# A change to a kernel

A Trainium2 kernel in raw Bass. Each change is traced through the code before it is run; then its result is given, and at the end why.

## The inputs

From the reference program:

~~~python
D_MODEL = 1024
BATCH = 1
SEQ = 1024
DEPTH = 1
DEC_BATCH = 8
DEC_SEQ = 16
PAST_LEN = 256
CHUNK = 64
W_A = D_MODEL // 2
DK = 128
DV = 128
H_A = W_A // DK
W_B = D_MODEL // 2
N_BLK_B = 8
BLK_W_B = W_B // N_BLK_B
CONV_W = 4
RG_C = 8.0
MIX_W = W_A + W_B
IN_COLS = 4 * W_A + 2 * W_B
PEER_HEADS = 8
N_SUBKEYS = 128
N_EXPERTS = N_SUBKEYS * N_SUBKEYS
PEER_TOPK = 16
PEER_DQ = 256
PEER_DHALF = PEER_DQ // 2
PEER_BLOCK = 256
PLE_DIM = 256
EPS = 1e-6
kernel_name = "hgrn2_rglru_peer_streaming_step"
_drawn_inputs = setup_inputs
def setup_inputs(seed: int = 0) -> dict:
    key = jax.random.key(seed)
    ks = jax.random.split(key, 32)
    def nrm(k, shape, s):
        return jax.random.normal(k, shape, jnp.float32) * s
    a0 = jax.random.uniform(ks[13], (DEPTH, W_B), jnp.float32, minval=0.9, maxval=0.999)
    s0 = a0 ** (1.0 / RG_C)
    lam = jnp.log(s0) - jnp.log1p(-s0)
    return {
        "x_prompt": nrm(ks[0], (BATCH, SEQ, D_MODEL), 1.0),
        "x_sample": nrm(ks[1], (DEC_BATCH, DEC_SEQ, D_MODEL), 1.0),
        "state_hgrn": nrm(ks[2], (DEPTH, DEC_BATCH, H_A, DK, DV), 0.5),
        "state_rglru": nrm(ks[3], (DEPTH, DEC_BATCH, W_B), 0.5),
        "state_conv": nrm(ks[4], (DEPTH, DEC_BATCH, CONV_W - 1, W_B), 1.0),
        "p_prompt": nrm(ks[5], (DEPTH, BATCH, SEQ, PLE_DIM), 1.0),
        "p_sample": nrm(ks[6], (DEPTH, DEC_BATCH, DEC_SEQ, PLE_DIM), 1.0),
        "g_mix": 1.0 + nrm(ks[7], (DEPTH, D_MODEL), 0.02),
        "w_in": nrm(ks[8], (DEPTH, D_MODEL, IN_COLS), D_MODEL ** -0.5),
        "lower_bounds": nrm(ks[9], (DEPTH + 1, W_A), 0.1),
        "g_hgrn_norm": 1.0 + nrm(ks[10], (DEPTH, W_A), 0.02),
        "conv_w": nrm(ks[11], (DEPTH, CONV_W, W_B), CONV_W ** -0.5),
        "conv_b": nrm(ks[12], (DEPTH, W_B), 0.01),
        "w_rg_a": nrm(ks[14], (DEPTH, N_BLK_B, BLK_W_B, BLK_W_B), BLK_W_B ** -0.5),
        "b_rg_a": nrm(ks[15], (DEPTH, W_B), 0.01),
        "w_rg_x": nrm(ks[16], (DEPTH, N_BLK_B, BLK_W_B, BLK_W_B), BLK_W_B ** -0.5),
        "b_rg_x": nrm(ks[17], (DEPTH, W_B), 0.01),
        "lambda_rg": lam,
        "w_out": nrm(ks[18], (DEPTH, MIX_W, D_MODEL), MIX_W ** -0.5),
        "g_ffn": 1.0 + nrm(ks[19], (DEPTH, D_MODEL), 0.02),
        "w_peer_q": nrm(ks[20], (DEPTH, D_MODEL, PEER_HEADS * PEER_DQ), D_MODEL ** -0.5),
        "peer_keys": nrm(ks[21], (DEPTH, PEER_HEADS, 2, N_SUBKEYS, PEER_DHALF), PEER_DHALF ** -0.5),
        "peer_u": nrm(ks[22], (DEPTH, N_EXPERTS, D_MODEL), D_MODEL ** -0.5),
        "peer_v": nrm(ks[23], (DEPTH, N_EXPERTS, D_MODEL), PEER_HEADS ** -0.5),
        "g_ple": 1.0 + nrm(ks[24], (DEPTH, D_MODEL), 0.02),
        "w_ple_gate": nrm(ks[25], (DEPTH, D_MODEL, D_MODEL), D_MODEL ** -0.5),
        "w_ple": nrm(ks[26], (DEPTH, PLE_DIM, D_MODEL), PLE_DIM ** -0.5),
        "g_final": 1.0 + nrm(ks[27], (D_MODEL,), 0.02),
    }
def setup_inputs(seed=0):
    import zlib
    import numpy as np
    out = dict(_drawn_inputs(seed))
    spreads = {}
    factors = {'g_hgrn_norm': 3.636,
     'b_rg_a': 22.591,
     'b_rg_x': 8.0,
     'g_ple': 200.0,
     'g_final': 30.2,
     'g_ffn': 3.744}
    for name, (base, spread) in spreads.items():
        noise = np.random.default_rng([zlib.crc32(name.encode()), seed]).standard_normal(out[name].shape)
        drawn = base * np.exp(spread * noise) if base else spread * noise
        out[name] = __import__('jax').numpy.asarray(drawn.astype(out[name].dtype))
    for name, factor in factors.items():
        out[name] = (out[name] * factor).astype(out[name].dtype)
    return out
~~~

## The kernel

This version passes the check below. Parts that the changes do not touch are left out, as marked.

~~~python
import numpy as np
from contextlib import ExitStack
import concourse.bass as bass
from concourse import mybir
F32 = mybir.dt.float32
F32R = mybir.dt.float32r
F16 = mybir.dt.float16
U32 = mybir.dt.uint32
I32 = mybir.dt.int32
ALU = mybir.AluOpType
ACT = mybir.ActivationFunctionType
AX = mybir.AxisListType
D = 1024
KC = D // 128
SEQ, DB, DS = 1024, 8, 16
T = SEQ + DB * DS
NT = T // 128
NPT = SEQ // 128
# ... lines 19 to 22 left out
PH = 8
K = 16
# ... lines 25 to 33 left out
class Order:
    def __init__(self, eng, sem, per=None, i=0, before=0):
        self.eng, self.sem, self.per, self.i, self.n = eng, sem, per, i, 0
        self.before = before
    def did(self, ins):
        ins.then_inc(self.sem, 1)
        self.n += 1
        return self.value()
    def value(self):
        return self.n if self.per is None else self.i * self.per + (self.before + self.n)
    def settle(self):
        self.eng.wait_ge(self.sem, self.value())
    def close(self):
        assert self.per is None or self.n == self.per, (self.n, self.per)
class Program:
    def __init__(self, nc, a, out, ctx):
        self.nc, self.a, self.out, self.ctx = nc, a, out, ctx
        self.h = ctx.enter_context(nc.sbuf_tensor("h", [128, NT, D], F32))
        self.ident = ctx.enter_context(nc.sbuf_tensor("ident", [128, 128], F32))
        self.apart = None
def wait_apart(e, P, sem, value):
    e.wait_ge(sem, value)
# ... lines 56 to 58 left out
def load_and_constants(P):
    nc, a = P.nc, P.a
    zeroed, made = (P.ctx.enter_context(nc.semaphore(x)) for x in ("ident_zeroed", "ident_made"))
    P.h_in = [P.ctx.enter_context(nc.semaphore(f"h_in{i}")) for i in range(NT // 3)]
    P.apart = P.ctx.enter_context(nc.semaphore("apart"))
    with nc.Block() as block:
# ... lines 65 to 70 left out
        def _(e):
            nc.gpsimd.memset(P.ident[:], 0.0).then_inc(zeroed, 1)
# ... lines 73 to 80 left out
def norm_transpose(P, name, gain, xhi, xlo, blocks=False, beside=None, loading=False, plain=None):
    nc = P.nc
    with ExitStack() as ctx:
        sb = lambda n, s, d=F32: ctx.enter_context(nc.sbuf_tensor(f"{name}_{n}", s, d))
# ... lines 85 to 93 left out
        with nc.Block() as block:
# ... lines 95 to 123 left out
            def _(e):
                def mean(i):
                    e.wait_ge(squared, i * 3 + 3)
                    s3 = stat[:, i * 3:i * 3 + 3]
                    nc.vector.tensor_scalar(s3, s3, 1.0 / D, EPS, ALU.mult, ALU.add).then_inc(mean_ready, 1)
# ... lines 129 to 175 left out
NPAR = CW + 4
class ChannelParameters:
    def __init__(self, P):
        nc, self.P = P.nc, P
        sb = lambda n, shape: P.ctx.enter_context(nc.sbuf_tensor(n, shape, F32))
        self.par = sb("par", [128, 4, NPAR])
        self.lbraw = sb("lbraw", [128, 2, 4])
        self.tmp = sb("par_tmp", [128, 6, 4])
        self.par_in, self.par_ready, self.act_par, self.dve_par = (
            P.ctx.enter_context(nc.semaphore(n)) for n in ("par_in", "par_ready", "act_par", "dve_par"))
    def load(self, e):
        nc, a, par, lbraw, par_in = self.P.nc, self.P.a, self.par, self.lbraw, self.par_in
        with nc.allow_non_contiguous_dma(reason="small per-channel vectors"):
            for j, v in ((GN, a["g_hgrn_norm"]), (CB, a["conv_b"]), (BA, a["b_rg_a"]), (BX, a["b_rg_x"]),
                         (SP8, a["lambda_rg"])):
                e.dma_start(par[:, :, j], v[0].rearrange("(i p) -> p i", p=128)).then_inc(par_in, 16)
# ... lines 192 to 197 left out
    def scalar(self, e):
# ... lines 199 to 203 left out
        nc.scalar.activation(tmp[:, 5], tmp[:, 4], ACT.Ln).then_inc(act_par, 1)
    def vector(self, e):
        nc, par, lbraw, tmp = self.P.nc, self.par, self.lbraw, self.tmp
# ... lines 207 to 209 left out
        def link(ins):
            o.did(ins)
            o.settle()
# ... lines 213 to 217 left out
        v.tensor_tensor(tmp[:, 3], tmp[:, 3], par[:, :, SP8], ALU.max).then_inc(dve_par, 1)
# ... lines 219 to 223 left out
        v.tensor_scalar(tmp[:, 4], tmp[:, 3], 1.0, None, ALU.add).then_inc(dve_par, 1)
        e.wait_ge(act_par, 3)
        link(v.tensor_scalar(tmp[:, 0], tmp[:, 4], 1.0, None, ALU.is_equal))
        link(v.scalar_tensor_tensor(out=tmp[:, 1], in0=tmp[:, 4], scalar=-1.0, in1=tmp[:, 0],
                                    op0=ALU.add, op1=ALU.add))
# ... lines 229 to 236 left out
class InputWeights:
# ... lines 238 to 241 left out
    def load(self, e, n, u):
        e.dma_start(self.raw[:, u], self.w_v[:, :, bass.ds(n * 128, 128)]).then_inc(self.w_in[u], 16)
# ... lines 244 to 330 left out
def mixers(P, z_dram, cat):
    nc, a, out = P.nc, P.a, P.out
    with ExitStack() as ctx:
        def sb(n, shape, d=F32):
            return ctx.enter_context(nc.sbuf_tensor(f"mx_{n}", shape, d))
        used = []
# ... lines 337 to 350 stand in the diff
        vmask = sb("vmask", [128, DB, 128])
        qdz = sb("qdz", [128, DB * (128 + DS)])
        wg = sb("wg", [128, 2, 128])
        rows_in = sb("rows_in", [128, 128])
        cols_out = sb("cols_out", [128, 128])
        rows_out = sb("rows_out", [36, 128])
        mask_p = sb("mask_p", [128, 128])
        mask_s = sb("mask_s", [128, 128])
# ... lines 359 to 365 stand in the diff
        ps_kd = flat[:, 1536:1536 + T].rearrange("p (t c) -> p t c", c=128)
        ps_ds = flat[:, 0:2048].rearrange("p (c n) -> p c n", n=128)
# ... lines 368 to 374 stand in the diff
            return x.rearrange("p (c n) -> p c n", n=n)
        consts, in_f, in_q, in_v, in_g, in_y, in_x, in_s, in_rows, in_wg = map(s, (
            "consts", "in_f", "in_q", "in_v", "in_g", "in_y", "in_x", "in_s", "in_rows", "in_wg"))
# ... lines 378 to 397 stand in the diff
        def load_rows(e, i):
            cols = bass.ds(i * 128, 128)
            e.dma_start(rows_in[0:24, :], a["state_conv"][0, :, :, cols].rearrange("b j c -> (b j) c")
                        ).then_inc(in_rows, 16)
            e.dma_start(rows_in[24:32, :], a["state_rglru"][0, :, cols]).then_inc(in_rows, 16)
        def load_wg(e, i):
            for w, src in ((0, a["w_rg_a"]), (1, a["w_rg_x"])):
                for q in range(2):
                    e.dma_start(wg[64 * q:64 * q + 64, w, 64 * q:64 * q + 64],
                                src[0, bass.ds(i * 2 + q, 1)].rearrange("a c d -> c (a d)")).then_inc(in_wg, 16)
        with nc.Block() as block:
            @block.sync
# ... lines 410 to 415 stand in the diff
                for m, value in ((mask_p, 1.0), (mask_s, 1.0), (bmask, 1.0), (scan_mask, 1.0), (att, 0.0), (qdz, 0.0),
# ... lines 417 to 423 stand in the diff
                                                  pattern=[[1, 128]], channel_multiplier=-1))
                for m, pat in ((bmask[:], [[-DS, DB]]),):
                    o.did(nc.gpsimd.affine_select(out=m, in_=m, compare_op=ALU.is_ge, fill=0.0, base=0,
                                                  pattern=pat, channel_multiplier=1))
                o.did(nc.gpsimd.memset(scan_mask[:, 0:SEQ].rearrange("p (c n) -> p c n", n=CH)[:, :, 0:1], 0.0))
                o.did(nc.gpsimd.memset(scan_mask[:, SEQ:T].rearrange("p (c n) -> p c n", n=DS)[:, :, 0:1], 0.0))
                o.settle()
                o.did(nc.gpsimd.memset(mask_p[0:CH, CH:128], 0.0))
                o.did(nc.gpsimd.affine_select(out=mask_s[:].rearrange("p (b r) -> p b r", r=DS),
                                              in_=mask_s[:].rearrange("p (b r) -> p b r", r=DS),
                                              compare_op=ALU.is_ge, fill=0.0, base=0,
                                              pattern=[[-DS, DB], [0, DS]], channel_multiplier=1))
                o.did(nc.gpsimd.affine_select(out=bmask[:], in_=bmask[:], compare_op=ALU.is_ge, fill=0.0,
                                              base=DS - 1, pattern=[[DS, DB]], channel_multiplier=-1))
                o.settle()
# ... lines 439 to 449 stand in the diff
            def _(e):
                nc.sync.sem_inc(stored, NSTORE * 16)
                def unit(i, more):
                    cols = bass.ds(i * 128, 128)
                    if more:
                        e.wait_ge(state_t, i + 1)
                        load_rows(e, i + 1)
                        e.wait_ge(v_t, i + 1)
                        load_v(e, i + 1)
                        e.wait_ge(gates, i + 1)
                        load_wg(e, i + 1)
                        e.wait_ge(kdec_ready, i + 1)
                        load_f(e, i + 1)
                        load_g(e, i + 1)
                    e.wait_ge(st_ready, i + 1)
                    e.dma_start(out["hgrn_p"][0, 0, bass.ds(i, 1)].rearrange("a d v -> d (a v)"),
                                states[:, NCH]).then_inc(stored, 16)
                    e.wait_ge(sn_ready, i + 1)
                    e.dma_start(out["hgrn_s"][0, :, bass.ds(i, 1)].rearrange("b a d v -> d (b a) v"),
# ... lines 469 to 478 stand in the diff
                    e.dma_start(out["conv_p"][0, 0, :, cols], rows_out[0:3, :]).then_inc(stored, 16)
                    e.dma_start(out["conv_s"][0, :, :, cols].rearrange("b j c -> (b j) c"),
                                rows_out[3:27, :]).then_inc(stored, 16)
                    e.dma_start(out["rglru_p"][0, :, cols], rows_out[27:28, :]).then_inc(stored, 16)
# ... lines 483 to 513 stand in the diff
                        f(dst[:].rearrange("p (n w) -> p n w", w=NW), gps[:, at:at + 3, 0:NW], ACT.Sigmoid,
                          bias=cur[:, bias:bias + 1]).then_inc(done, 1)
                    e.wait_ge(sig_r, i + 1)
                    e.wait_ge(exp_cum, i * 2 + 2)
                    f(sf[:], r[:], ACT.Tanh, scale=cur[:, SP8:SP8 + 1]).then_inc(exp_a, 1)
                    e.wait_ge(exp_a, i * 2 + 1)
# ... lines 520 to 547 stand in the diff
                                         cur[:, CB:CB + 1], ALU.mult, ALU.add))
                    e.wait_ge(sig_f, i + 1)
                    v.tensor_scalar(sf[:], sf[:], cur[:, LB1:LB1 + 1], cur[:, LB:LB + 1],
                                    ALU.mult, ALU.add).then_inc(f_ready, 1)
                    e.wait_ge(f_ready, i + 1)
                    link(v.tensor_scalar(zf[:], sf[:], -1.0, 1.0, ALU.mult, ALU.add))
                    for j in range(1, 4):
                        tap = cur[:, CW + j:CW + j + 1]
                        link(v.scalar_tensor_tensor(out=xc[:, PROMPT], in0=xp[:, j:j + SEQ], scalar=tap,
                                                    in1=xc[:, PROMPT], op0=ALU.mult, op1=ALU.add))
                        ins = v.scalar_tensor_tensor(out=by(xc[:, SAMPLE], DS), in0=xs[:, :, j:j + DS], scalar=tap,
                                                     in1=by(xc[:, SAMPLE], DS), op0=ALU.mult, op1=ALU.add)
                        if j < 3:
                            link(ins)
# ... lines 562 to 567 stand in the diff
                    for cols, n in ((PROMPT, CH), (SAMPLE, DS)):
                        c = by(sf[:, cols], n)
                        ins = v.tensor_tensor(by(cum[:, cols], n), c[:, :, n - 1:n].broadcast_to(list(c.shape)), c,
                                              ALU.subtract)
                        if n == DS:
                            ins.then_inc(dl_ready, 1)
# ... lines 574 to 584 stand in the diff
                    o.settle()
                    v.tensor_copy(by(qdz[:], 128 + DS)[:, :, 0:DS], by(zq[:, SAMPLE], DS)).then_inc(qdz_ready, 1)
                    e.wait_ge(v_tok, i + 1)
                    for b in range(DB):
                        ins = v.tensor_scalar(vmask[:, b], vtok[:, NPT], bmask[:, b:b + 1], None, ALU.mult)
                    ins.then_inc(vmask_ready, 1)
                    wait_apart(e, P, att_sum, i + 1)
                    v.copy_predicated(att[:, 0:NPT], mask_p[:].bitcast(I32).rearrange("p (a n) -> p a n", a=1)
                                      .broadcast_to([128, NPT, 128]), ps_att[:, 0:NPT])
                    v.copy_predicated(att[:, NPT], mask_s[:].bitcast(I32), ps_att[:, NPT]).then_inc(att_ready, 1)
                    e.wait_ge(kdec_t, i + 1)
                    v.tensor_copy(kdtok[:], ps_kd).then_inc(kdec_tok, 1)
                    e.wait_ge(exp_a, i * 2 + 2)
                    link(v.tensor_tensor(cum[:], r[:], r[:], ALU.mult))
# ... lines 599 to 605 stand in the diff
                        if c % (NCH // 2) == 0:
                            e.wait_ge(ds_ready, i * 2 + c // (NCH // 2) + 1)
                        ins = v.scalar_tensor_tensor(out=states[:, c + 1], in0=states[:, c], scalar=e1[:, at:at + 1],
                                                     in1=ds_of(c), op0=ALU.mult, op1=ALU.add)
                        if c < NCH - 1:
                            link(ins)
                        else:
                            ins.then_inc(st_ready, 1)
                    e.wait_ge(dss_ready, i + 1)
                    e.wait_ge(in_s, (i + 1) * 16)
                    for b in range(DB):
                        at = SEQ + (b + 1) * DS - 1
                        ins = v.scalar_tensor_tensor(out=snew[:, b], in0=s0[:, b], scalar=e1[:, at:at + 1],
# ... lines 619 to 659 stand in the diff
                    last.then_inc(v_t, 1)
                    e.wait_ge(in_wg, (i + 1) * 64)
                    e.wait_ge(xc_ready, i + 1)
# ... lines 663 to 667 left out
                    last.then_inc(gates, 1)
# ... lines 669 to 681 left out
                    for c in range(NCH):
                        t, half = c // 2, slice(CH * (c % 2), CH * (c % 2) + CH)
                        last = mm(ds_of(c), kdtok[half, t], vtok[half, t], start=True, stop=True)
                        if c % (NCH // 2) == NCH // 2 - 1:
                            last.then_inc(ds_ready, 1)
                    e.wait_ge(vmask_ready, i + 1)
                    for q in range(2):
# ... lines 689 to 694 stand in the diff
                        if t == 4:
                            e.wait_ge(sn_ready, i + 1)
                        mm(ps_o[:, t], att[:, t], vtok[:, t], start=True, stop=False, skip_group_check=True)
                        for q in range(2):
                            half = slice(CH * q, CH * q + CH)
                            mm(ps_o[half, t], zq[:, t * 128 + CH * q:t * 128 + CH * q + CH], states[:, 2 * t + q],
                               start=False, stop=True, skip_group_check=True)
                    mm(ps_o[:, NPT], att[:, NPT], vtok[:, NPT], start=True, stop=False, skip_group_check=True)
                    for b in range(DB):
                        last = mm(ps_o[:, NPT], qdz[:, b * 128:(b + 1) * 128], s0[:, b], start=False,
                                  stop=b == DB - 1, skip_group_check=True)
                    last.then_inc(o_sum, 1)
                    e.wait_ge(oc_ready, i + 1)
                    tr(ps_rows, cols_out[:], P.ident[:]).then_inc(oc_t, 1)
                    e.wait_ge(on_ready, i + 1)
                    for t in range(NT):
                        last = tr(ps_ont[:, t], on[:, t], P.ident[:])
                    last.then_inc(on_t, 1)
        nc.clear_and_free_semaphores(used)
        nc.all_engine_barrier()
def output_projection(P, cat):
    nc = P.nc
    w_v = P.a["w_out"][0].rearrange("(k p) c -> p k c", p=128)
    with ExitStack() as ctx:
        def sb(n, shape, d=F32):
            return ctx.enter_context(nc.sbuf_tensor(f"op_{n}", shape, d))
# ... lines 721 to 728 left out
        with nc.Block() as block:
# ... lines 730 to 749 left out
            def _(e):
# ... lines 751 to 760 left out
                for t in range(NT):
                    e.wait_ge(summed, t + 1)
                    nc.vector.tensor_tensor(P.h[:, t], po[:, t % 3], P.h[:, t], ALU.add).then_inc(added, 1)
# ... lines 764 to 791 left out
        sb = lambda n, shape: self.ctx.enter_context(nc.sbuf_tensor(f"rs_{n}", shape, F32))
# ... lines 793 to 807 left out
def route_scores(P, xhi, xlo, sv, si, loads):
    nc = P.nc
    raw, kraw, w_in = loads.raw, loads.kraw, loads.w_in
    with ExitStack() as ctx:
        def sb(n, shape, d=F32):
            return ctx.enter_context(nc.sbuf_tensor(f"rs_{n}", shape, d))
# ... lines 814 to 826 left out
        with nc.Block() as block:
# ... lines 828 to 863 left out
            def _(e):
# ... lines 865 to 870 left out
                def rank(i, u):
# ... lines 872 to 878 left out
                    wait_apart(e, P, o.sem, o.value())
# ... lines 880 to 882 left out
                    wait_apart(e, P, o.sem, o.value())
                    for t in range(NT):
                        o.did(v.max(val[t][:, 8:16], rest[:, t]))
                    wait_apart(e, P, o.sem, o.value())
# ... lines 887 to 904 left out
            def _(e):
# ... lines 906 to 908 left out
                with e.Fori(0, HP // 2) as i:
                    for u in range(2):
# ... lines 911 to 913 left out
                        nc.tensor.transpose(pk[:, u * 128:(u + 1) * 128], kraw[:, u], P.ident[:]).then_inc(k_t, 1)
# ... lines 915 to 930 left out
SUB = 32
NSUB = TD // SUB
QUAD = 4
# ... lines 934 to 940 left out
class Gathered:
    def __init__(self, P, ctx):
        nc = P.nc
        sb = lambda n, shape, d=F32: ctx.enter_context(nc.sbuf_tensor(f"ga_{n}", shape, d))
        s = lambda n: ctx.enter_context(nc.semaphore(f"ga_{n}"))
        self.rows = sb("rows", [128, GT, PH * K], U32)
# ... lines 947 to 952 left out
    def fetch(self, nc, table, m, dst, sem):
# ... lines 954 to 956 left out
        ).then_inc(sem, 16)
class OutputLoads:
    def __init__(self, P, ctx, region, w_dram, act_dram):
# ... lines 960 to 965 left out
        sem = lambda n: ctx.enter_context(nc.semaphore(f"eo_{n}"))
        self.wa_in = [sem(f"wa_in{u}") for u in range(2)]
        self.v_in = [sem(f"v_in{u}") for u in range(2)]
    def rows(self, e, g, jj):
# ... lines 970 to 988 left out
def experts(P, xhi, xlo, plain, ga, sv, si_of, region, act_dram, w_dram, after):
    nc = P.nc
    u_v = P.a["peer_u"][0].rearrange("(e x j) d -> x e j d", e=4, j=NK)
    with ExitStack() as ctx:
        def sb(n, shape, d=F32):
            return ctx.enter_context(nc.sbuf_tensor(f"ea_{n}", shape, d))
# ... lines 995 to 1002 left out
        rows = sb("rows", [128, 3, PH * K])
# ... lines 1004 to 1012 left out
        cur = sb("cur", [128, 2, 4, SUB], F16)
# ... lines 1014 to 1025 left out
        made, self_ok, shifted, exped, rows_ready, rows_t, picks_hi, picks_done = map(
            s, ("made", "self", "shifted", "exped", "rows", "rows_t", "picks_hi", "picks_done"))
        cur_ready, onehot_j, scaled_hi, scaled_lo, w_summed, w_ready = map(
# ... lines 1029 to 1047 left out
        with nc.Block() as block:
# ... lines 1049 to 1115 left out
            def _(e):
# ... lines 1117 to 1122 left out
                def gelu(q, r, n):
# ... lines 1124 to 1126 left out
                    nc.scalar.activation(stage[:, u, n * ND_W:(n + 1) * ND_W], pa[:, u, n, 0:ND_W],
                                         ACT.Gelu_apprx_tanh).then_inc(gelued, 1)
                def weights(i, v, q):
                    e.wait_ge(w_out[v], (i + 1) * 16)
                    e.wait_ge(w_summed, (i * 2 + v) * (2 * NB) + q + 1 + 4)
                    dst = wt[:, v, :, q * QUAD:(q + 1) * QUAD].rearrange("p j t -> p t j")
                    nc.scalar.activation(dst, pw[:, q % 2], ACT.Copy, scale=1.0 / G_SCALE).then_inc(w_ready, 1)
# ... lines 1134 to 1139 left out
                def exponentials(i):
                    e.wait_ge(shifted, i + 1)
                    nc.scalar.activation(rows[:, 2], rows[:, 2], ACT.Exp).then_inc(exped, 1)
# ... lines 1143 to 1171 left out
                nc.scalar.activation(ga.dots[:], ga.dots[:], ACT.Gelu_apprx_tanh).then_inc(ga.dots_gelu, 1)
            @block.vector
            def _(e):
# ... lines 1175 to 1194 left out
                def best_sums(o, i):
# ... lines 1196 to 1210 left out
                    wait_apart(e, P, o.sem, o.value())
                    for h in range(PH):
                        o.did(v_.max(best[:, h, 0:8], flat[h]))
                    wait_apart(e, P, o.sem, o.value())
                    for h in range(PH):
                        o.did(v_.max_index(at[:, h, 0:8], best[:, h, 0:8], flat[h]))
                    wait_apart(e, P, o.sem, o.value())
                    for h in range(PH):
                        o.did(v_.match_replace(flat[h], best[:, h, 0:8], flat[h], LOWEST))
                def next_sums(o, i):
                    wait_apart(e, P, o.sem, o.value())
                    for h in range(PH):
                        o.did(v_.max(best[:, h, 8:16], flat[h]))
                    wait_apart(e, P, o.sem, o.value())
# ... lines 1225 to 1292 left out
                def dot(m, r, before, dst):
                    e.wait_ge(fetched[r], before * 16 + 16)
                    v_.tensor_tensor_reduce(out=ring[r], in0=ring[r], in1=plain[:, m % GT], scale=1.0, scalar=0.0,
                                            op0=ALU.mult, op1=ALU.add, accum_out=dst).then_inc(ga.dotted, 1)
# ... lines 1297 to 1307 left out
                def keep_dots(n, per, first):
                    e.wait_ge(ga.dotted, n * per + (first + per))
                    v_.tensor_copy(ga.dots[:, bass.ds(n * per + first, per)], acc[:, 0:per]).then_inc(ga.dots_ready, 1)
# ... lines 1311 to 1318 left out
                PER = 5 * PH + 23
                def dense_picks(o, i, more):
                    e.wait_ge(ga.dots_ready, i + 1)
                    e.wait_ge(picks_done, i + 1)
                    steps = {0: lambda: next_sums(o, i + GT), 2: lambda: subkey(o, 0), 3: lambda: subkey(o, 1),
                             4: lambda: softmax(o, i + GT).then_inc(rows_ready, 1)}
# ... lines 1325 to 1341 left out
                with e.Fori(0, Q_W) as i:
                    m = 0
                    e.wait_ge(ga.dots_ready, i + (ND + 1))
                    for v in range(2):
                        n = i * 2 + v
                        v_.tensor_copy(cur[:, v], picks[:, :, bass.ds(n * SUB, SUB)]).then_inc(cur_ready, 1)
                        e.wait_ge(cur_ready, n + 1)
# ... lines 1349 to 1369 left out
            def _(e):
# ... lines 1371 to 1400 left out
                with e.Fori(0, ND) as i:
                    quad(i * Q_DENSE + GT)
                    quad(i * Q_DENSE + (GT + 1))
                    e.wait_ge(rows_ready, i + 1)
# ... lines 1405 to 1417 left out
def expert_outputs(P, ga, loads):
# ... lines 1419 to 1421 left out
    with ExitStack() as ctx:
        def sb(n, shape, d=F32):
            return ctx.enter_context(nc.sbuf_tensor(f"eo_{n}", shape, d))
# ... lines 1425 to 1434 left out
        HELD = ND // 2
        SEQ = tuple(x for t in range(HELD) for x in (t, HELD + t))
# ... lines 1437 to 1452 left out
        with nc.Block() as block:
# ... lines 1454 to 1460 left out
            def _(e):
                def rows(g, jj):
# ... lines 1463 to 1499 left out
            def _(e):
# ... lines 1501 to 1521 left out
                def add(g, t, q):
# ... lines 1523 to 1526 left out
                    v.tensor_tensor(h_t, part[:, q], h_t, ALU.add).then_inc(added, 1)
# ... lines 1528 to 1531 left out
                def gather(g, u, c):
# ... lines 1533 to 1536 left out
                    v.scalar_tensor_tensor(out=h_t, in0=ring[:, m % RING], scalar=share[:, m:m + 1], in1=h_t,
                                           op0=ALU.mult, op1=ALU.add).then_inc(gathered, 1)
# ... lines 1539 to 1601 left out
class EmbeddingLoads:
    QW = D // 4
# ... lines 1604 to 1607 left out
        sb = lambda n, shape: ctx.enter_context(nc.sbuf_tensor(f"ie_{n}", shape, F32))
# ... lines 1609 to 1625 left out
def input_embedding(P, xhi, xlo, loads):
# ... lines 1627 to 1629 left out
    NQT, PER = D // QW, 2
    SPLITS = NB // PER
    with ExitStack() as ctx:
        def sb(n, shape, d=F32):
            return ctx.enter_context(nc.sbuf_tensor(f"ie_{n}", shape, d))
# ... lines 1635 to 1759 left out
def build(nc, a, out):
    assert TG == NW
    with ExitStack() as ctx:
        P = Program(nc, a, out, ctx)
# ... lines 1764 to 1767 left out
        P.channels = ChannelParameters(P)
# ... lines 1769 to 1780 left out
        with nc.sbuf_tensor("cat", [128, KC, T], F32) as cat:
            mixers(P, z_dram, cat)
            output_projection(P, cat)
        with nc.sbuf_tensor("region", [128, REGION], F32) as region, ExitStack() as held:
# ... lines 1785 to 1829 left out
~~~

## The check

Each version is built for the chip and then run in the instruction-level simulator with its race detector on. The run must end, and the outputs must be finite and agree with the reference within bounds. A version can fail by a data race, a semaphore race, a deadlock, NaN or inf, wrong values, a read of memory that it has not written, or a refusal by the build. The simulator fills memory that was never written with NaN and refuses most reads of bytes that still belong to an earlier tile. The race detector takes semaphore waits and drains, with what follows from them, as order. Queue order serves between TensorE's matmuls and transposes, except in the row-tile case below; on another engine it does not order a compute instruction's write after an earlier compute instruction's read, whatever the distance. It also counts as data races, when nothing orders them, two engines on one PSUM bank and 32-partition quadrant, reads included; two matmuls from different row tiles of one tiling mode into one bank and quadrant; and two Pool instructions in which different Q7 cores both read or both write the same 16 partitions, the cores being counted from each operand's start partition. A wait on an engine's compute instruction covers its earlier compute instructions. Most reads of SBUF or PSUM bytes last written under another tensor's name are refused, padding included.

## Change 1, to the kernel above

~~~diff
--- before.py
+++ after.py
@@ -337,14 +337,15 @@
         def s(n):
             used.append(nc.alloc_semaphore(f"mx_{n}"))
             return used[-1]
-        zq, zf, zv, zg, zy = (sb(n, [128, T]) for n in ("zq", "zf", "zv", "zg", "zy"))
-        xp = sb("xp", [128, SEQ + 3])
-        xs = sb("xs", [128, DB, DS + 3])
-        sf, sq, cum, e1, e2, e3, xc, r, ig = (sb(n, [128, T]) for n in (
-            "sf", "sq", "cum", "e1", "e2", "e3", "xc", "r", "ig"))
+        zf, zv, zg, zy = (sb(n, [128, T]) for n in ("zf", "zv", "zg", "zy"))
+        zq_two, xc_two = sb("zq", [128, 2, T]), sb("xc", [128, 2, T])
+        xp_two, xs_two = sb("xp", [128, 2, SEQ + 3]), sb("xs", [128, 2, DB, DS + 3])
+        sf, sq, cum, e1, e2, e3, r, ig = (sb(n, [128, T]) for n in (
+            "sf", "sq", "cum", "e1", "e2", "e3", "r", "ig"))
         gs = sb("gs", [128, T])
         scan_mask = sb("scan_mask", [128, T])
-        vtok, kdtok, att, on = (sb(n, [128, NT, 128]) for n in ("vtok", "kdtok", "att", "on"))
+        vtok, kdtok, att = (sb(n, [128, NT, 128]) for n in ("vtok", "kdtok", "att"))
+        on = kdtok
         states = sb("states", [128, NCH + 1, 128])
         s0 = sb("s0", [128, DB, 128])
         snew = sb("snew", [128, DB, 128])
@@ -359,7 +360,7 @@
         bmask = sb("bmask", [128, DB])
         rs = sb("rs", [128, NT])
         par = P.channels.par
-        cur = sb("cur", [128, NPAR])
+        cur_two = sb("cur", [128, 2, NPAR])
         gps = ctx.enter_context(nc.psum_tensor("mx_ps", [128, 8, 512], F32))
         flat = gps[:].rearrange("p b n -> p (b n)")
         ps_v = flat[:, 0:T].rearrange("p (t c) -> p t c", c=128)
@@ -368,7 +369,7 @@
         ds_of = lambda c: ps_ds[:, (c % 2) * (NCH // 2) + c // 2]
         ps_dss = flat[:, 2048:3072].rearrange("p (c n) -> p c n", n=128)
         ps_att, ps_o, ps_ont = ps_v, ps_kd, ps_v
-        ps_state = gps[:, 6, 0:128]
+        ps_states = [gps[:, 6, 0:128], gps[:, 6, 256:384]]
         ps_rows = gps[:, 6, 128:256]
         PROMPT, SAMPLE = slice(0, SEQ), slice(SEQ, T)
         def by(x, n):
@@ -378,20 +379,20 @@
         def z_of(i, c):
             return z_dram[bass.ds(i + 4 * c, 1)].rearrange("a p t -> p (a t)")
         def load_z(e, dst, i, c, sem):
-            e.dma_start(dst[:], z_of(i, c)).then_inc(sem, 16)
+            e.dma_start(dst, z_of(i, c)).then_inc(sem, 16)
         def load_f(e, i):
-            load_z(e, zf, i, 1, in_f)
+            load_z(e, zf[:], i, 1, in_f)
         def load_q(e, i):
-            load_z(e, zq, i, 0, in_q)
+            load_z(e, zq_two[:, i % 2], i, 0, in_q)
         def load_v(e, i):
-            load_z(e, zv, i, 2, in_v)
+            load_z(e, zv[:], i, 2, in_v)
         def load_g(e, i):
-            load_z(e, zg, i, 3, in_g)
+            load_z(e, zg[:], i, 3, in_g)
         def load_y(e, i):
-            load_z(e, zy, i, 5, in_y)
+            load_z(e, zy[:], i, 5, in_y)
         def load_x(e, i):
-            e.dma_start(xp[:, 3:], z_of(i, 4)[:, PROMPT]).then_inc(in_x, 16)
-            e.dma_start(xs[:, :, 3:], by(z_of(i, 4)[:, SAMPLE], DS)).then_inc(in_x, 16)
+            e.dma_start(xp_two[:, i % 2, 3:], z_of(i, 4)[:, PROMPT]).then_inc(in_x, 16)
+            e.dma_start(xs_two[:, i % 2, :, 3:], by(z_of(i, 4)[:, SAMPLE], DS)).then_inc(in_x, 16)
         def load_s(e, i):
             e.dma_start(s0[:], a["state_hgrn"][0, :, bass.ds(i, 1)].rearrange("b a d v -> d (b a) v")
                         ).then_inc(in_s, 16)
@@ -410,6 +411,8 @@
             def _(e):
                 for load in (load_f, load_x, load_v, load_q, load_g, load_s, load_y):
                     load(e, 0)
+                load_x(e, 1)
+                load_q(e, 1)
             @block.gpsimd
             def _(e):
                 o = Order(e, consts)
@@ -417,7 +420,7 @@
                                  (wg, 0.0), (rows_in, 0.0), (cols_out, 0.0)):
                     o.did(nc.gpsimd.memset(m[:], value))
                 o.did(nc.gpsimd.memset(states[:, 0], 0.0))
-                o.did(nc.gpsimd.memset(xp[:, 0:3], 0.0))
+                o.did(nc.gpsimd.memset(xp_two[:, :, 0:3], 0.0))
                 o.settle()
                 for m in (mask_p, mask_s):
                     o.did(nc.gpsimd.affine_select(out=m[:], in_=m[:], compare_op=ALU.is_ge, fill=0.0, base=0,
@@ -439,11 +442,11 @@
         (stored, cur_ready, all_used, sig_f, sig_q, sig_g, sig_r, sig_i, f_ready, ln_f, cum_ready, dl_ready,
          exp_cum, exp_dl, exp_a, qk_ready, kdec_ready, v_t, kdec_t, v_tok, kdec_tok, vmask_ready, ds_ready, dss_ready,
          st_ready, sn_ready, att_sum, att_ready, qdz_ready, o_sum, o_sq, ms_ready, rms_root, on_ready, on_t,
-         state_t, xc_ready, silu_g, gates, va_ready, sqrt_b, gelu_y, oc_ready, oc_t, rows_ready, self_ok) = (s(n) for n in (
+         state_t, sf_used, e3_used, xc_ready, silu_g, gates, va_ready, sqrt_b, gelu_y, oc_ready, oc_t, rows_ready, self_ok) = (s(n) for n in (
              "stored", "cur", "used", "sig_f", "sig_q", "sig_g", "sig_r", "sig_i", "f", "ln_f", "cum", "dl",
              "exp_cum", "exp_dl", "exp_a", "qk", "kdec", "v_t", "kdec_t", "v_tok", "kdec_tok", "vmask", "ds", "dss",
              "st", "sn", "att_sum", "att", "qdz", "o_sum", "o_sq", "ms", "rms_root", "on", "on_t",
-             "state_t", "xc", "silu_g", "gates", "va", "sqrt_b", "gelu_y", "oc", "oc_t", "rows", "self"))
+             "state_t", "sf_used", "e3_used", "xc", "silu_g", "gates", "va", "sqrt_b", "gelu_y", "oc", "oc_t", "rows", "self"))
         NSTORE = 6
         with nc.Block() as block:
             @block.sync
@@ -469,10 +472,12 @@
                                 snew[:]).then_inc(stored, 16)
                     if more:
                         e.wait_ge(o_sum, i + 1)
-                        load_q(e, i + 1)
+                        if i + 2 < 4:
+                            load_q(e, i + 2)
                         load_s(e, i + 1)
                         e.wait_ge(oc_ready, i + 1)
-                        load_x(e, i + 1)
+                        if i + 2 < 4:
+                            load_x(e, i + 2)
                         e.wait_ge(gelu_y, i + 1)
                         load_y(e, i + 1)
                     e.wait_ge(rows_ready, i + 1)
@@ -483,31 +488,37 @@
                     e.dma_start(out["rglru_s"][0, :, cols], rows_out[28:36, :]).then_inc(stored, 16)
                 load_rows(e, 0)
                 load_wg(e, 0)
-                with e.Fori(0, 3) as i:
-                    unit(i, True)
-                unit(3, False)
+                for i in range(4):
+                    unit(i, i < 3)
                 e.wait_ge(stored, 5 * NSTORE * 16)
             @block.scalar
             def _(e):
                 f = nc.scalar.activation
-                with e.Fori(0, 4) as i:
-                    e.wait_ge(all_used, i + 1)
+                def head(i):
                     e.wait_ge(in_f, (i + 1) * 16)
+                    if i > 0:
+                        e.wait_ge(sf_used, i)
                     f(sf[:], zf[:], ACT.Sigmoid).then_inc(sig_f, 1)
                     e.wait_ge(in_q, (i + 1) * 16)
-                    f(sq[:], zq[:], ACT.Sigmoid).then_inc(sig_q, 1)
+                    f(sq[:], zq_two[:, i % 2], ACT.Sigmoid).then_inc(sig_q, 1)
                     e.wait_ge(in_g, (i + 1) * 16)
+                    if i > 0:
+                        e.wait_ge(e3_used, i)
                     f(e3[:], zg[:], ACT.Sigmoid).then_inc(sig_g, 1)
+                    e.wait_ge(f_ready, i + 1)
+                    f(cum[:], sf[:], ACT.Ln).then_inc(ln_f, 1)
+                head(0)
+                for i in range(4):
+                    cur = cur_two[:, i % 2]
                     e.wait_ge(v_t, i + 1)
                     f(vtok[:], ps_v, ACT.Copy).then_inc(v_tok, 1)
-                    e.wait_ge(f_ready, i + 1)
-                    f(cum[:], sf[:], ACT.Ln).then_inc(ln_f, 1)
                     e.wait_ge(cum_ready, i + 1)
                     f(e1[:], sf[:], ACT.Exp).then_inc(exp_cum, 1)
                     f(e2[:], sf[:], ACT.Exp, scale=-1.0).then_inc(exp_cum, 1)
                     e.wait_ge(dl_ready, i + 1)
                     e.wait_ge(silu_g, i + 1)
                     f(e3[:], cum[:], ACT.Exp).then_inc(exp_dl, 1)
+                    e.wait_ge(all_used, i + 1)
                     e.wait_ge(cur_ready, i + 1)
                     e.wait_ge(gates, i + 1)
                     for dst, at, bias, done in ((r, 0, BA, sig_r), (ig, 3, BX, sig_i)):
@@ -520,28 +531,30 @@
                     f(r[:], r[:], ACT.Exp, scale=cur[:, NSP8:NSP8 + 1]).then_inc(exp_a, 1)
                     e.wait_ge(va_ready, i + 1)
                     f(sf[:], sf[:], ACT.Sqrt).then_inc(sqrt_b, 1)
+                    if i + 1 < 4:
+                        head(i + 1)
                     e.wait_ge(o_sum, i + 1)
-                    f(cum[:].rearrange("p (t c) -> p t c", c=128), ps_o, ACT.Square).then_inc(o_sq, 1)
+                    e.wait_ge(oc_ready, i + 1)
+                    f(r[:].rearrange("p (t c) -> p t c", c=128), ps_o, ACT.Square).then_inc(o_sq, 1)
                     e.wait_ge(ms_ready, i + 1)
                     f(rs[:], rs[:], ACT.Sqrt).then_inc(rms_root, 1)
                     e.wait_ge(in_y, (i + 1) * 16)
-                    f(sq[:], zy[:], ACT.Gelu_apprx_tanh).then_inc(gelu_y, 1)
+                    f(ig[:], zy[:], ACT.Gelu_apprx_tanh).then_inc(gelu_y, 1)
             @block.vector
             def _(e):
                 v = nc.vector
                 nc.vector.sem_inc(all_used, 1)
-                PER = 40
-                with e.Fori(0, 4) as i:
-                    o = Order(e, self_ok, PER, i)
-                    def link(ins):
-                        o.did(ins)
-                        o.settle()
-                    e.wait_ge(all_used, i + 1)
-                    v.tensor_copy(cur[:], par[:, bass.ds(i, 1)].rearrange("p a n -> p (a n)")).then_inc(cur_ready, 1)
+                o = Order(e, self_ok)
+                def link(ins):
+                    o.did(ins)
+                    o.settle()
+                def head(i):
+                    zq, xc, xp, xs, cur = (x[:, i % 2] for x in (zq_two, xc_two, xp_two, xs_two, cur_two))
+                    v.tensor_copy(cur, par[:, i]).then_inc(cur_ready, 1)
                     e.wait_ge(cur_ready, i + 1)
                     e.wait_ge(state_t, i + 1)
                     e.wait_ge(in_x, (i + 1) * 32)
-                    link(v.tensor_copy(xs[:, :, 0:3], ps_state[:, 0:24].rearrange("p (b j) -> p b j", j=3)))
+                    link(v.tensor_copy(xs[:, :, 0:3], ps_states[i % 2][:, 0:24].rearrange("p (b j) -> p b j", j=3)))
                     link(v.tensor_scalar(xc[:, PROMPT], xp[:, 0:SEQ], cur[:, CW:CW + 1], cur[:, CB:CB + 1],
                                          ALU.mult, ALU.add))
                     link(v.tensor_scalar(by(xc[:, SAMPLE], DS), xs[:, :, 0:DS], cur[:, CW:CW + 1],
@@ -562,6 +575,8 @@
                         else:
                             ins.then_inc(xc_ready, 1)
                     e.wait_ge(xc_ready, i + 1)
+                def main(i):
+                    zq, xc, xp, xs, cur = (x[:, i % 2] for x in (zq_two, xc_two, xp_two, xs_two, cur_two))
                     e.wait_ge(ln_f, i + 1)
                     v.tensor_tensor_scan(sf[:], scan_mask[:], cum[:], 0.0, ALU.mult, ALU.add).then_inc(cum_ready, 1)
                     e.wait_ge(cum_ready, i + 1)
@@ -574,11 +589,11 @@
                         else:
                             o.did(ins)
                     e.wait_ge(sig_q, i + 1)
-                    link(v.tensor_tensor(zq[:], zq[:], sq[:], ALU.mult))
+                    link(v.tensor_tensor(zq, zq, sq[:], ALU.mult))
                     e.wait_ge(sig_g, i + 1)
                     v.tensor_tensor(gs[:], zg[:], e3[:], ALU.mult).then_inc(silu_g, 1)
                     e.wait_ge(exp_cum, i * 2 + 2)
-                    o.did(v.tensor_tensor(zq[:], zq[:], e1[:], ALU.mult))
+                    o.did(v.tensor_tensor(zq, zq, e1[:], ALU.mult))
                     v.tensor_tensor(e2[:], zf[:], e2[:], ALU.mult).then_inc(qk_ready, 1)
                     e.wait_ge(exp_dl, i + 1)
                     v.tensor_tensor(e3[:], zf[:], e3[:], ALU.mult).then_inc(kdec_ready, 1)
@@ -599,7 +614,7 @@
                     v.scalar_tensor_tensor(out=sf[:], in0=cum[:], scalar=1.0, in1=sf[:],
                                            op0=ALU.add, op1=ALU.mult).then_inc(va_ready, 1)
                     e.wait_ge(sig_i, i + 1)
-                    link(v.tensor_tensor(ig[:], ig[:], xc[:], ALU.mult))
+                    link(v.tensor_tensor(ig[:], ig[:], xc, ALU.mult))
                     e.wait_ge(stored, (i + 1) * NSTORE * 16)
                     for c in range(NCH):
                         at = (c + 1) * CH - 1
@@ -619,41 +634,54 @@
                                                      in1=ps_dss[:, b], op0=ALU.mult, op1=ALU.add)
                     ins.then_inc(sn_ready, 1)
                     e.wait_ge(sqrt_b, i + 1)
-                    link(v.tensor_tensor(ig[:], ig[:], sf[:], ALU.mult))
+                    v.tensor_tensor(ig[:], ig[:], sf[:], ALU.mult).then_inc(sf_used, 1)
+                    e.wait_ge(sf_used, i + 1)
                     first_a, first_b = by(r[:, SAMPLE], DS)[:, :, 0], by(ig[:, SAMPLE], DS)[:, :, 0]
-                    link(v.tensor_tensor(e3[:, 0:DB], first_a, ps_state[:, 24:32], ALU.mult))
-                    link(v.tensor_tensor(first_b, first_b, e3[:, 0:DB], ALU.add))
+                    link(v.tensor_tensor(e3[:, 0:DB], first_a, ps_states[i % 2][:, 24:32], ALU.mult))
+                    v.tensor_tensor(first_b, first_b, e3[:, 0:DB], ALU.add).then_inc(e3_used, 1)
+                    e.wait_ge(e3_used, i + 1)
                     link(v.memset(first_a, 0.0))
-                    link(v.tensor_tensor_scan(xc[:], r[:], ig[:], 0.0, ALU.mult, ALU.add))
+                    link(v.tensor_tensor_scan(xc, r[:], ig[:], 0.0, ALU.mult, ALU.add))
                     o.did(v.tensor_copy(cols_out[:, 0:3], xp[:, SEQ:SEQ + 3]))
                     o.did(v.tensor_copy(cols_out[:, 3:27].rearrange("p (b j) -> p b j", j=3), xs[:, :, DS:DS + 3]))
                     o.did(v.tensor_copy(cols_out[:, 27:28], xc[:, SEQ - 1:SEQ]))
                     v.tensor_copy(cols_out[:, 28:36], by(xc[:, SAMPLE], DS)[:, :, DS - 1]).then_inc(oc_ready, 1)
+                def tail(i):
+                    zq, xc, xp, xs, cur = (x[:, i % 2] for x in (zq_two, xc_two, xp_two, xs_two, cur_two))
                     e.wait_ge(o_sq, i + 1)
-                    link(v.tensor_reduce(rs[:], cum[:].rearrange("p (t c) -> p t c", c=128), AX.X, ALU.add))
+                    link(v.tensor_reduce(rs[:], r[:].rearrange("p (t c) -> p t c", c=128), AX.X, ALU.add))
                     v.tensor_scalar(rs[:], rs[:], 1.0 / 128, EPS, ALU.mult, ALU.add).then_inc(ms_ready, 1)
                     e.wait_ge(rms_root, i + 1)
                     link(v.reciprocal(rs[:], rs[:]))
                     v.tensor_tensor(on[:], ps_o, rs[:].rearrange("p (t a) -> p t a", a=1).broadcast_to([128, NT, 128]),
                                     ALU.mult).then_inc(on_ready, 1)
                     e.wait_ge(gelu_y, i + 1)
-                    link(v.tensor_tensor(cat[:, bass.ds(i + 4, 1)].rearrange("p a t -> p (a t)"), xc[:], sq[:],
+                    link(v.tensor_tensor(cat[:, i + 4], xc, ig[:],
                                          ALU.mult))
                     e.wait_ge(oc_t, i + 1)
                     v.tensor_copy(rows_out[:], ps_rows[0:36]).then_inc(rows_ready, 1)
                     e.wait_ge(on_t, i + 1)
                     e.wait_ge(stored, (i + 1) * NSTORE * 16)
-                    v.scalar_tensor_tensor(out=cat[:, bass.ds(i, 1)].rearrange("p a t -> p (a t)"),
+                    v.scalar_tensor_tensor(out=cat[:, i],
                                            in0=flat[:, 0:T], scalar=cur[:, GN:GN + 1], in1=gs[:],
                                            op0=ALU.mult, op1=ALU.mult).then_inc(all_used, 1)
-                    o.close()
+                head(0)
+                for i in range(4):
+                    main(i)
+                    if i + 1 < 4:
+                        head(i + 1)
+                    tail(i)
             @block.tensor
             def _(e):
                 mm, tr = nc.tensor.matmul, nc.tensor.transpose
-                with e.Fori(0, 4) as i:
+                def state_rows(i):
+                    e.wait_ge(in_rows, (i + 1) * 32)
+                    e.wait_ge(all_used, max(i, 1))
+                    tr(ps_states[i % 2], rows_in[:], P.ident[:]).then_inc(state_t, 1)
+                state_rows(0)
+                for i in range(4):
+                    zq, xc = zq_two[:, i % 2], xc_two[:, i % 2]
                     e.wait_ge(all_used, i + 1)
-                    e.wait_ge(in_rows, (i + 1) * 32)
-                    tr(ps_state, rows_in[:], P.ident[:]).then_inc(state_t, 1)
                     e.wait_ge(in_v, (i + 1) * 16)
                     for t in range(NT):
                         last = tr(ps_v[:, t], zv[:, t * 128:(t + 1) * 128], P.ident[:])
@@ -689,6 +717,8 @@
                         last = mm(ps_dss[:, 4 * q:4 * q + 4].rearrange("p b n -> p (b n)"), kdtok[:, NPT],
                                   vmask[:, 4 * q:4 * q + 4].rearrange("p b n -> p (b n)"), start=True, stop=True)
                     last.then_inc(dss_ready, 1)
+                    if i + 1 < 4:
+                        state_rows(i + 1)
                     e.wait_ge(st_ready, i + 1)
                     e.wait_ge(qdz_ready, i + 1)
                     for t in range(NPT):
~~~

### Trace

1. The hunks, in order.
   - Buffers: `zq`, `xc`, `xp`, `xs` and `cur` get two slots each; `on` becomes an alias of `kdtok`.
   - `ps_states` is two regions, `gps[:, 6, 0:128]` and `gps[:, 6, 256:384]`; `ps_rows` stays at `gps[:, 6, 128:256]`.
   - `load_q` and `load_x` write slot `i % 2`, still on the single semaphores `in_q` and `in_x`.
   - First block: the sync engine also issues `load_x(e, 1)` and `load_q(e, 1)`. The Pool memset covers both slots of `xp_two`.
   - New semaphores: `sf_used`, `e3_used`.
   - Sync loop: unrolled; units 0 and 1 load q and x for `i + 2`.
   - ScalarE: `head(i + 1)` moves ahead of the `o_sum` wait; Square goes to `r`, Gelu to `ig`.
   - VectorE: split into `head`, `main`, `tail`, with `head(i + 1)` between `main(i)` and `tail(i)`; one unrolled `Order`.
   - TensorE: `state_rows(i + 1)` is issued after the `dss` matmuls of i.

2. Operands and space. Growth per partition is zq and xc 2×4608, xp 4108, xs 608 and cur one NPAR row, less 4608 for `on`: about 9.2 KiB. The total cannot be formed. `cur_two[:, i % 2]` is [128, NPAR], and `par[:, i]` matches it. `cat[:, i + 4]` is [128, T]. Both slots of xp columns 0:3 are zeroed under their own name, xs columns 0:3 are written by `head`, and DMAs fill the rest. This closes.

3. Reuse of ScalarE's buffers. Does `head(i + 1)` overwrite data still in use?
   - `sf`: `e.wait_ge(sf_used, i)` follows the last read of sf, the multiply into ig.
   - `e3`: `e3_used` follows the last read of e3.
   - `sq`: its read precedes `va_ready`, which ScalarE waited on before Sqrt.
   - `cum`: its last VectorE read is the `va_ready` instruction.
   - `r` and `ig`: Square and Gelu follow `e.wait_ge(oc_ready, i + 1)`, after the scan. The next sigmoids follow `e.wait_ge(all_used, i + 1)`, after tail's reads.

   All close on those waits.

4. `on = kdtok`. The kdtok matmuls precede `o_sum`, which the Square waits on; `ms_ready` and `rms_root` carry that to the write of `on`. The next kdtok copy is in `main(i + 1)`, after tail's `e.wait_ge(on_t, i + 1)`. Closed.

5. Deadlock. For i = 0, VectorE `head(1)` needs `state_t` 2, `in_x` 64 and `sig_f` 2.
   - `state_rows(1)` needs `in_rows` 64, whose loads start at `state_t` 1, and `all_used` 1.
   - `sig_f` 2 needs `in_f` 32, loaded after `kdec_ready` 1, and `sf_used` 1, from `main(0)`.
   - ScalarE's `f_ready` 2 comes from `head(1)` on VectorE, which waits only on the earlier `sig_f`.
   - Iteration 3 calls no further head.

   No cycle appears in the printed lines.

6. The load semaphores. Which increments can meet `e.wait_ge(in_q, (i + 1) * 16)` at i = 0, threshold 16? In the first block `load_q(0)` adds 16 and `load_q(1)` adds 16 to the same `in_q`, with no wait between. ScalarE's first Sigmoid of `zq_two[:, 0]` needs the first of these. The Trainium skill's DMA page states that completion is not FIFO per issuing engine, and that two DMAs in flight on one semaphore let a wait pass before the earlier one has landed: each of up to 16 DMA engines posts its part independently. So 16 can consist partly or wholly of `load_q(1)`'s increments.

7. `in_x` likewise. `load_x(0)` adds 32 by two DMAs and `load_x(1)` adds another 32, also unseparated. `head(0)` waits `e.wait_ge(in_x, (i + 1) * 32)`, that is 32 out of a possible 64. Before the change `load_x(i + 1)` was issued only after `oc_ready`, which follows VectorE's wait for load i, so the threshold was the full outstanding sum. `in_rows`, at 32 per pair, keeps that property: `load_rows(i + 1)` follows `state_t` i + 1, which follows the wait for all earlier rows.

8. Could the end of the first block settle the loads? The printed code waits explicitly for them afterwards and does not wait inside that block. The question can be tested without it: unit 0 issues `load_x(2)` after `oc_ready` 1, while VectorE's wait for 64 is in `head(1)`, after `main(0)` raises `oc_ready`. Thus loads 1 and 2 can both be outstanding when 64 is awaited, out of a possible 96. For q, unit 0 issues `load_q(2)` after `o_sum` 1, and TensorE reaches `o_sum` 1 with no dependence on ScalarE's wait for `in_q` 32. The middle trip has the same ambiguity. Only the last trip's threshold (128, or 64 for q) is the full sum. The suspicion stands.

9. Bank 6. `state_rows(1)` writes `gps[:, 6, 256:384]` on all 128 partitions. VectorE in `main(0)` reads `ps_states[0][:, 24:32]`, in the same bank and quadrants. The transpose waits `in_rows` 64 and `all_used` 1; neither follows that read. VectorE's `dss_ready` wait covers the matmuls before the transpose, not the transpose. Its `state_t` 2 wait comes later, in `head(1)`. Nothing orders the two. Disjoint columns do not help: the Trainium skill's PSUM page makes any two engines on one bank and quadrant a collision.

10. A second bank-6 pair: `oc_ready` 1 releases `tr(ps_rows, ...)` on TensorE, while VectorE goes straight to `head(1)` and reads `ps_states[1][:, 0:24]`. VectorE's `oc_t` wait is only in `tail(0)`. This is also unordered, and it is a second data race.

11. Forecast. Steps 9 and 10 would each fail the check as a PSUM data race, but they lie in the later part of unit 0 and after it. Steps 6 and 7 come at the very first waits of the mixer, where the threshold can be met by increments of either of two outstanding loads. The expected first failure is a semaphore race on `in_x` or `in_q`, with the bank-6 data race behind it.

Verdict before the run: it fails with a semaphore race (chance of passing: 3 in 100).

### Result

The version failed with a semaphore race.

~~~text
SemaphoreRace: Activation (I-891) waits for semaphore $129 mx_in_q >= 16, which can be met by SP (I-735) (incremented it to 16) and also by SP (I-741) (incremented it to 32): on hardware the wait may pass after either.
~~~

## Trying a fix

Step 6 found it: `load_q(e, 0)` (SP, I-735) and `load_q(e, 1)` (SP, I-741) both feed $129 `mx_in_q`, so the 16 awaited by Activation I-891 may come from either. Step 7's `in_x` has the same slip; steps 9 and 10's bank 6 pairs need mending too.

~~~diff
--- before.py
+++ after.py
@@ -370,11 +370,13 @@
         ps_dss = flat[:, 2048:3072].rearrange("p (c n) -> p c n", n=128)
         ps_att, ps_o, ps_ont = ps_v, ps_kd, ps_v
-        ps_states = [gps[:, 6, 0:128], gps[:, 6, 256:384]]
-        ps_rows = gps[:, 6, 128:256]
+        ps_states = [gps[:, 6 + u, 0:128] for u in range(2)]
+        ps_rows = [gps[:, 6 + u, 128:256] for u in range(2)]
         PROMPT, SAMPLE = slice(0, SEQ), slice(SEQ, T)
         def by(x, n):
             return x.rearrange("p (c n) -> p c n", n=n)
-        consts, in_f, in_q, in_v, in_g, in_y, in_x, in_s, in_rows, in_wg = map(s, (
-            "consts", "in_f", "in_q", "in_v", "in_g", "in_y", "in_x", "in_s", "in_rows", "in_wg"))
+        consts, in_f, in_v, in_g, in_y, in_s, in_rows, in_wg = map(s, (
+            "consts", "in_f", "in_v", "in_g", "in_y", "in_s", "in_rows", "in_wg"))
+        in_q = [s(f"in_q{u}") for u in range(2)]
+        in_x = [s(f"in_x{u}") for u in range(2)]
         def z_of(i, c):
             return z_dram[bass.ds(i + 4 * c, 1)].rearrange("a p t -> p (a t)")
@@ -384,5 +386,5 @@
             load_z(e, zf[:], i, 1, in_f)
         def load_q(e, i):
-            load_z(e, zq_two[:, i % 2], i, 0, in_q)
+            load_z(e, zq_two[:, i % 2], i, 0, in_q[i % 2])
         def load_v(e, i):
             load_z(e, zv[:], i, 2, in_v)
@@ -392,6 +394,6 @@
             load_z(e, zy[:], i, 5, in_y)
         def load_x(e, i):
-            e.dma_start(xp_two[:, i % 2, 3:], z_of(i, 4)[:, PROMPT]).then_inc(in_x, 16)
-            e.dma_start(xs_two[:, i % 2, :, 3:], by(z_of(i, 4)[:, SAMPLE], DS)).then_inc(in_x, 16)
+            e.dma_start(xp_two[:, i % 2, 3:], z_of(i, 4)[:, PROMPT]).then_inc(in_x[i % 2], 16)
+            e.dma_start(xs_two[:, i % 2, :, 3:], by(z_of(i, 4)[:, SAMPLE], DS)).then_inc(in_x[i % 2], 16)
         def load_s(e, i):
             e.dma_start(s0[:], a["state_hgrn"][0, :, bass.ds(i, 1)].rearrange("b a d v -> d (b a) v")
@@ -500,5 +502,5 @@
                         e.wait_ge(sf_used, i)
                     f(sf[:], zf[:], ACT.Sigmoid).then_inc(sig_f, 1)
-                    e.wait_ge(in_q, (i + 1) * 16)
+                    e.wait_ge(in_q[i % 2], (i // 2 + 1) * 16)
                     f(sq[:], zq_two[:, i % 2], ACT.Sigmoid).then_inc(sig_q, 1)
                     e.wait_ge(in_g, (i + 1) * 16)
@@ -554,5 +556,5 @@
                     e.wait_ge(cur_ready, i + 1)
                     e.wait_ge(state_t, i + 1)
-                    e.wait_ge(in_x, (i + 1) * 32)
+                    e.wait_ge(in_x[i % 2], (i // 2 + 1) * 32)
                     link(v.tensor_copy(xs[:, :, 0:3], ps_states[i % 2][:, 0:24].rearrange("p (b j) -> p b j", j=3)))
                     link(v.tensor_scalar(xc[:, PROMPT], xp[:, 0:SEQ], cur[:, CW:CW + 1], cur[:, CB:CB + 1],
@@ -660,5 +662,5 @@
                                          ALU.mult))
                     e.wait_ge(oc_t, i + 1)
-                    v.tensor_copy(rows_out[:], ps_rows[0:36]).then_inc(rows_ready, 1)
+                    v.tensor_copy(rows_out[:], ps_rows[i % 2][0:36]).then_inc(rows_ready, 1)
                     e.wait_ge(on_t, i + 1)
                     e.wait_ge(stored, (i + 1) * NSTORE * 16)
@@ -736,5 +738,5 @@
                     last.then_inc(o_sum, 1)
                     e.wait_ge(oc_ready, i + 1)
-                    tr(ps_rows, cols_out[:], P.ident[:]).then_inc(oc_t, 1)
+                    tr(ps_rows[i % 2], cols_out[:], P.ident[:]).then_inc(oc_t, 1)
                     e.wait_ge(on_ready, i + 1)
                     for t in range(NT):
~~~

Load i + 2 reaches its slot's semaphore only after `o_sum` or `oc_ready` i + 1, hence after the wait for load i, so each threshold is the full sum. With banks 6 and 7 by parity, `state_rows(i + 1)` and head i + 1 keep off the bank of trip i, and `all_used` covers reuse. The risks are two more semaphores, a hidden user of bank 7 in left-out lines, and a second fault in the reordered heads; all seem modest. Chance of passing: 82 in 100.

The patched version passed the check.

The pass confirms that the patched version has no race that the check finds; the patched version was not run on a chip. The per-slot semaphores cure the fault, and both early loads and the early `head(i + 1)` stay, with no wait added. The move to bank 7 was not tested alone, so the pass does not prove that it was needed. That left-out lines leave bank 7 alone was an assumption.

## Why change 1 failed

The deciding rule comes from the message and from the Trainium skill's DMA page: the up to 16 engines of a DMA finish independently, so a wait for 16 on a semaphore that two DMAs in flight share can pass before the first has landed. A semaphore for each in-flight slot prevents that. Before the change, `load_q(e, i + 1)` came only after `o_sum` i + 1, which followed the wait for load i. On a chip, the Sigmoid could read `zq_two[:, 0]` before it landed.

The trace in hindsight. The forecast of the first failure was right, and steps 6 and 8 decided it.

Step 5 is false in "which waits only on the earlier `sig_f`": `head(1)` also waits for `cur_ready` 2, `state_t` 2 and `in_x` 64. Its conclusion survives, as the patched version runs to the end with the same order of heads.

Step 11 is false in "at the very first waits of the mixer": ScalarE waits for `in_f` first, and VectorE for `cur_ready` and `state_t` before `in_x`.

The result settles step 8's doubt: the block's end did not separate the loads. No run reported the `in_x` race or the bank 6 races of steps 9 and 10, but they follow from the code. The patched version lacks them: the state rows and `ps_rows` of one trip share a bank, and those of the next trip use the other. `oc_ready` orders the two users within a trip, and `all_used` orders the next use of that bank.

To carry over. When a DMA load is issued a trip earlier into a second buffer slot, check at each wait that every increment it does not count is ordered after the wait, or after the increments that it counts. If one is ordered after neither, give each slot its own semaphore or add the missing order.
